# A change to a kernel

A Trainium2 kernel in Tile for eight cores. Each change is traced through the code before it is run; then its result is given, and at the end why.

## The inputs

From the reference program:

~~~python
D_MODEL = 2048
BATCH = 1
SEQ = 512
DEPTH = 1
D_SSD = D_MODEL // 2
D_ATT = D_MODEL // 4
D_SC = D_MODEL // 4
D_MIX = D_SSD + D_ATT + D_SC
SSD_HEAD_DIM = 64
SSD_HEADS = D_SSD // SSD_HEAD_DIM
SSD_GROUPS = 2
SSD_HEADS_PER_GROUP = SSD_HEADS // SSD_GROUPS
SSD_STATE = 128
SSD_CONV = 4
SSD_CHUNK = 128
SSD_CONV_DIM = D_SSD + 2 * SSD_GROUPS * SSD_STATE
ATT_HEAD_DIM = 64
ATT_HEADS = D_ATT // ATT_HEAD_DIM
IDX_HEADS = 8
IDX_DIM = 64
TOPK_MAX = 256
Q_BLOCK = 128
REL_BUCKETS = 32
REL_MAX_DIST = 128
SC_GROUPS = 8
SC_CONV = 3
D_FF = 5632
FFN_CONV = 3
NORM_EPS = 1e-6
IN_SIZES = (D_SSD, SSD_CONV_DIM, SSD_HEADS,
            D_ATT, D_ATT, D_ATT,
            IDX_HEADS * IDX_DIM, IDX_DIM, IDX_HEADS,
            D_SC, D_SC, D_SC)
D_IN_PROJ = (D_SSD + SSD_CONV_DIM + SSD_HEADS + 3 * D_ATT
             + IDX_HEADS * IDX_DIM + IDX_DIM + IDX_HEADS + 3 * D_SC)
kernel_name = "hybrid_ssd_dsa_shortconv_block"
~~~

The reference program's inputs, by name, type and shape, before any split over the cores:

~~~text
x: bfloat16 [1, 512, 2048]
norm_mix: bfloat16 [1, 2048]
w_in: bfloat16 [1, 2048, 6232]
ssd_conv_w: bfloat16 [1, 4, 1536]
ssd_conv_b: bfloat16 [1, 1536]
ssd_dt_bias: bfloat16 [1, 16]
ssd_a_log: bfloat16 [1, 16]
ssd_d: bfloat16 [1, 16]
ssd_norm: bfloat16 [1, 1024]
att_q_norm: bfloat16 [1, 64]
att_k_norm: bfloat16 [1, 64]
rel_bias: bfloat16 [32, 8]
sc_conv_w: bfloat16 [1, 3, 512]
w_out: bfloat16 [1, 2048, 2048]
norm_ffn: bfloat16 [1, 2048]
ffn_w_gate: bfloat16 [1, 2048, 5632]
ffn_w_up: bfloat16 [1, 2048, 5632]
ffn_conv_w: bfloat16 [1, 3, 5632]
ffn_w_down: bfloat16 [1, 5632, 2048]
~~~

## The kernel

This version passes the check below.

~~~python
import contextlib
import math
import ml_dtypes
import numpy as np
import concourse.bass as bass
import concourse.tile as tile
from concourse import mybir
BF = mybir.dt.bfloat16
F32 = mybir.dt.float32
ACTF = mybir.ActivationFunctionType
ALU = mybir.AluOpType
AX = mybir.AxisListType
GROUPS = [list(range(8))]
ALL = ("core_a", "core_b", "hbm")
EPS = 1e-6
NEG = -1e30
O_Z, O_XS, O_B, O_C, O_DT = 0, 1024, 2048, 2304, 2560
O_Q, O_K, O_V, O_QI, O_KI, O_W = 2576, 3088, 3600, 4112, 4624, 4688
O_SB, O_SC, O_SH = 4696, 5208, 5720
def input_shard_spec():
    return {
        "ssd_dt_bias": (None, ALL),
        "ssd_a_log": (None, ALL),
        "ssd_d": (None, ALL),
        "ssd_norm": (None, ALL),
        "rel_bias": (None, ALL),
        "sc_conv_w": (None, None, ALL),
        "ffn_w_gate": (None, None, ALL),
        "ffn_w_up": (None, None, ALL),
        "ffn_conv_w": (None, None, ALL),
    }
def _bucket(n):
    n = np.maximum(n, 0)
    large = 16 + (
        np.log(np.maximum(n, 16).astype(np.float32) / np.float32(16)) / np.float32(math.log(8.0)) * np.float32(16)
    ).astype(np.int32)
    return np.where(n < 16, n, np.minimum(large, 31))
def _bf(a):
    return np.ascontiguousarray(a, dtype=np.float32).astype(ml_dtypes.bfloat16)
def _constants(nc):
    c = {}
    p = np.arange(128)
    wide = np.zeros((128, 1200), np.float32)
    wide[:, 0:128] = np.eye(128)
    wide[:, 176:304] = (p[:, None] <= p[None, :])
    wide[:, 304:432] = (p[:, None] // 64 == p[None, :] // 64) / 64.0
    wide[:, 432:560] = 1.0
    wide[:96, 128:176] = (np.arange(96)[:, None] % 48 == np.arange(48)[None, :])
    wide[:, 560:688] = np.eye(128)[::-1]
    wide[:, 688:816] = np.eye(128) * NEG
    wide[0:4, 816:944] = 1.0 / 512
    wide[4:8, 944:1072] = 1.0 / 512
    wide[0:8, 1072:1200] = 1.0 / 2048
    c["bfc"] = nc.inline_tensor(_bf(wide), name="c_bf")
    m2 = np.zeros((128, 129), np.float32)
    m2[:, 0:128] = (p[:, None] % 64 == p[None, :] % 64)
    m2[:, 128] = EPS
    c["m2"] = nc.inline_tensor(m2, name="c_m2")
    f = np.zeros((128, 144), np.float32)
    f[:, 0:128] = (p[:, None] <= p[None, :])
    for r in range(96):
        for h in range(8):
            f[r, 128 + h] = float(h % 2 == r // 48)
    for r in range(96):
        for h in range(2):
            for b in range(4):
                f[r, 136 + 4 * h + b] = float(r % 32 == 2 * b + h)
    c["f32c"] = nc.inline_tensor(f, name="c_f32")
    oh = np.zeros((32, 512), np.float32)
    dist = 511 - np.arange(512)
    oh[_bucket(dist), np.arange(512)] = 1.0
    c["onehot"] = nc.inline_tensor(_bf(oh), name="c_onehot")
    m = np.zeros((8, 48, 512), np.float32)
    for core in range(8):
        for b in range(3):
            for i in range(16):
                q = 128 * (b + 1) + 16 * core + i
                m[core, b * 16 + i, q + 1:] = NEG
    c["cmask"] = nc.inline_tensor(_bf(m.reshape(8 * 48, 512)), name="c_cmask")
    return c
def kernel(tc, ins, outs):
    nc = tc.nc
    con = _constants(nc)
    pid = nc.sync.partition_id()
    grp = pid // 4
    pid_v = nc.vector.partition_id()
    V, S, G, T = nc.vector, nc.scalar, nc.gpsimd, nc.tensor
    stack = contextlib.ExitStack()
    P = stack.enter_context(tc.sbuf_pool(name="persist", bufs=1))
    psum = stack.enter_context(tc.psum_pool(name="psum", bufs=1))
    x = ins["x"][0]
    win = ins["w_in"][0].rearrange("(k p) c -> p k c", p=128)
    info = {
        False: mybir.DependencyInfo(mybir.DependencyClass.NoSync, mybir.DependencyReason.DATA),
        True: mybir.DependencyInfo(mybir.DependencyClass.Sync, mybir.DependencyReason.DATA),
    }
    def after(later, *earlier, sync=False):
        for e in earlier:
            tc.add_manual_dep(later.ins, e.ins.name, info[sync], reason="order")
        return later
    dma = nc.sync.dma_start
    bulk = []
    def load(out, in_, gate=None):
        d = dma(out=out, in_=in_)
        if len(bulk) >= 3:
            after(d, bulk[-3], sync=True)
        if gate is not None:
            after(d, gate, sync=True)
        bulk.append(d)
        return d
    bfc = P.tile([128, 1200], BF, name="bfc")
    m2c = P.tile([128, 129], F32, name="m2c")
    f32c = P.tile([128, 144], F32, name="f32c")
    sm = P.tile([128, 21], BF, name="sm")
    smf = P.tile([128, 21], F32, name="smf")
    sm2 = P.tile([128, 20], BF, name="sm2")
    smf2 = P.tile([128, 20], F32, name="smf2")
    x1g = P.tile([128, 2, 8, 512], BF, name="x1g")
    ss2r = P.tile([128, 8, 4], F32, name="ss2r")
    wg = P.tile([128, 16, 640], BF, name="wg")
    wu = P.tile([128, 16, 640], BF, name="wu")
    w5 = P.tile([128, 16, 128], BF, name="w5")
    wo = P.tile([128, 16, 256], BF, name="wo")
    x1T = P.tile([128, 2, 512], BF, name="x1T")
    ident, trib, blk, ones, dup48, flip, negI = (
        bfc[:, 0:128], bfc[:, 176:304], bfc[:, 304:432], bfc[:, 432:560], bfc[0:96, 128:176],
        bfc[:, 560:688], bfc[:, 688:816])
    epsc = m2c[:, 128:129]
    trif = f32c[:, 0:128]
    stack.enter_context(tc.manual_schedule(engines={mybir.EngineType.PE, mybir.EngineType.SP, mybir.EngineType.Pool, mybir.EngineType.Activation}))
    grp_pe = nc.tensor.partition_id() // 4
    phase1 = contextlib.ExitStack()
    A = phase1.enter_context(tc.sbuf_pool(name="phase1", bufs=1))
    scratch = phase1.enter_context(tc.tile_pool(name="dram", bufs=1, space=bass.MemoryType.DRAM))
    NB = {"acc": 4, "s": 2, "t": 2}
    def bank(tag, shape, dt=F32):
        return psum.tile(shape, dt, tag=tag, bufs=NB[tag], name="ps_" + tag)
    def f2k(shape, name):
        return A.tile(shape, F32, name=name, tag="f2k", bufs=5)
    pre0 = S.preload_act_table_set("natural_log_exp_and_others")
    G.memset(sm[:], 0.0)
    sc = A.tile([128, 256], F32, name="sc")
    sf = A.tile([128, 256], F32, name="sf")
    thr = A.tile([128, 1], F32, name="thr")
    cnt = A.tile([128, 1], F32, name="cnt")
    for a, v in ((sc, NEG), (sf, NEG), (thr, 0.0), (cnt, 0.0)):
        G.memset(a[:], v)
    grow = A.tile([1, 640], BF, name="grow")
    G.memset(grow[:], NEG)
    G.memset(sm2[:], 0.0)
    da3 = A.tile([128, 3, 32], F32, name="da3")
    G.memset(da3[:], 0.0)
    hT = A.tile([128, 4, 8, 256], BF, name="hT")
    qir = A.tile([64, 8, 48], BF, name="qir")
    kir = A.tile([72, 8, 64], BF, name="kir")
    dtr = A.tile([128, 8, 16], F32, name="dtr")
    bcr = A.tile([128, 4, 512], BF, name="bcr")
    mkr = A.tile([128, 3, 512], BF, name="mkr")
    ysr = A.tile([128, 8, 512], BF, name="ysr")
    ssr = A.tile([128, 8, 4], F32, name="ssr")
    m2r = A.tile([128, 8, 512], BF, name="m2r")
    def e4k(shape, dt, name):
        return A.tile(shape, dt, name=name, tag="e4k", bufs=3)
    xg = e4k([128, 2, 1024], BF, "xg")
    xo, gB = xg[:, 0], xg[:, 1]
    sh = e4k([128, 2, 1024], BF, "sh")
    sq, hh = sh[:, 0], sh[:, 1]
    for h in range(2):
        dma(out=xo[64 * h:64 * h + 64].rearrange("t (q c) -> t q c", q=4),
            in_=x[bass.ds(pid * 64, 64), :].rearrange("t (q h c) -> t h q c", q=4, h=2)[:, h])
    dma(out=m2c[:], in_=con["m2"][:, :])
    for h in range(2):
        dma(out=gB[64 * h:64 * h + 64].rearrange("t (q c) -> t q c", q=4),
            in_=ins["norm_mix"][0:1, :].rearrange("o (q h c) -> o h q c", q=4, h=2)[:, h].to_broadcast([64, 4, 256]))
    dma(out=bfc[:, 0:176], in_=con["bfc"][:, 0:176])
    cc = tc.collective(
        replica_groups=GROUPS,
        shared_outs=[hT[:], qir[:], kir[:], dtr[:], bcr[:], mkr[:], ysr[:], ssr[:], m2r[:], x1g[:], ss2r[:]],
        sems=18,
    )
    cstack = contextlib.ExitStack()
    cc = cstack.enter_context(cc)
    sem = list(cc.sems)
    def send(n, out, in_, wait=True, acquire=None, **kw):
        cc.remote_dma_broadcast_einops(out, in_, remote_sem=sem[n], **kw)
        if wait:
            arrive(n, acquire if acquire is not None else out)
    def arrive(n, acquire):
        cc.wait_inc(sem[n], 16, acquire=[acquire])
    def wload(name, cols, gate=None, parts=1):
        w = A.tile([128, 16, sum(n for _, n in cols)], BF, name=name, tag="w", bufs=3)
        st = 16 // parts
        for i in range(parts):
            ks = slice(st * i, st * i + st)
            o = 0
            for off, n in cols:
                load(w[:, ks, o:o + n], win[:, ks, off if isinstance(off, slice) else bass.ds(off, n)], gate=gate)
                o += n
        return w
    wQ = wload("wQ", [(O_QI + pid * 64, 64), (O_V + pid * 64, 64)])
    sx = A.tile([128, 2], F32, name="sx")
    S.activation(sq[:, 0:512], xo[:, 0:512], ACTF.Square, accum_out=sx[:, 0:1])
    V.scalar_tensor_tensor(sq[:, 512:1024], xo[:, 512:1024], 1.0, xo[:, 512:1024], ALU.mult, ALU.mult, accum_out=sx[:, 1:2])
    pss = bank("s", [128, 1])
    for i in range(2):
        T.matmul(pss[:], lhsT=m2c[:, 0:128], rhs=sx[:, i:i + 1], start=(i == 0), stop=(i == 1))
    rst = A.tile([128, 1], F32, name="rst")
    S.activation(rst[:], pss[:], ACTF.Ln, bias=epsc, scale=1.0 / 2048)
    S.activation(rst[:], rst[:], ACTF.Exp, scale=-0.5)
    hS = A.tile([128, 4, 4, 64], BF, name="hS")
    for q in range(4):
        cs = slice(256 * q, 256 * q + 256)
        V.scalar_tensor_tensor(hh[:, cs], xo[:, cs], rst[:], gB[:, cs], ALU.mult, ALU.mult)
        tph = bank("t", [128, 2, 128], BF)
        for j in range(2):
            T.transpose(tph[:, j, :], hh[:, 256 * q + 128 * j:256 * q + 128 * j + 128], ident)
        hv = hS[:, q].rearrange("p (h j) t -> p h j t", h=2)
        cp = [(V.tensor_copy if h else S.copy)(hv[:, h], tph[:, :, 64 * h:64 * h + 64]) for h in range(2)]
        send((0, 1, 16, 17)[q], hT[:, q], hS[:, q].rearrange("p k t -> p (k t)"), wait=False, repeat="R p f -> S p R f")
    for q in range(4):
        arrive((0, 1, 16, 17)[q], hT[:, q])
    gate = cp[1]
    relb = A.tile([32, 1], BF, name="relb")
    onehot = A.tile([32, 512], BF, name="onehot")
    cmask = A.tile([48, 512], BF, name="cmask")
    dtb = A.tile([128, 2], BF, name="dtb")
    alog = A.tile([128, 2], BF, name="alog")
    scv = ins["ssd_conv_w"][0].rearrange("t c -> c t")
    sbv = ins["ssd_conv_b"].rearrange("o c -> c o")
    wX = A.tile([128, 16, 128], BF, name="wX", tag="w", bufs=3)
    after(dma(out=relb[:], in_=ins["rel_bias"][:, :]), gate, sync=True)
    after(dma(out=onehot[:], in_=con["onehot"][:, :]), gate, sync=True)
    load(wX[:, 0:8, :], win[:, 0:8, bass.ds(O_XS + pid * 128, 128)], gate=gate)
    wK = wload("wK", [(slice(O_KI, O_KI + 72), 72)], gate=gate)
    load(wX[:, 8:16, :], win[:, 8:16, bass.ds(O_XS + pid * 128, 128)])
    wT = A.tile([128, 16, 16], BF, name="wT")
    def hk(k):
        return hT[:, k // 4, :, 64 * (k % 4):64 * (k % 4) + 64]
    def proj(w, m, acc=None, ks=(0, 16)):
        if acc is None:
            acc = bank("acc", [128, 512])
        for k in range(*ks):
            T.matmul(acc[:m], lhsT=w[:, k, :], rhs=hk(k), start=(k == 0), stop=(k == 15))
        return acc
    accQ = proj(wQ, 128)
    aS = A.tile([64, 8, 48], BF, name="aS")
    aSi = S.copy(aS[:].rearrange("p s (b i) -> p b s i", b=3), accQ[0:64].rearrange("p (b s i) -> p b s i", b=4, s=8)[:, 1:4])
    load(wT[:], win[:, :, O_DT:O_DT + 16])
    dma(out=f32c[:], in_=con["f32c"][:, :])
    dma(out=cmask[:], in_=con["cmask"][bass.ds(pid * 48, 48), :])
    for o, c in ((0, pid * 128), (4, 1024 + grp * 128), (8, 1280 + grp * 128)):
        dma(out=sm[:, o:o + 4], in_=scv[bass.ds(c, 128), :])
    for j, off in ((1, 1024 + grp * 128), (2, 1280 + grp * 128), (0, pid * 128)):
        dma(out=sm[:, 12 + j:13 + j], in_=sbv[bass.ds(off, 128), :])
    dma(out=dtb[:], in_=ins["ssd_dt_bias"][0:1, :].to_broadcast([128, 2]))
    dma(out=alog[:], in_=ins["ssd_a_log"][0:1, :].to_broadcast([128, 2]))
    send(2, qir[:], aS[:], wait=False, rearrange="R p S f -> S p R f")
    accX = proj(wX, 128, ks=(0, 8))
    kps = bank("s", [72, 64])
    for k in range(16):
        T.matmul(kps[:], lhsT=wK[:, k, :], rhs=hS[:, k // 4, k % 4, :], start=(k == 0), stop=(k == 15))
    kS = A.tile([72, 64], BF, name="kS")
    kSi = S.copy(kS[:], kps[:])
    send(14, kir[:], kS[:], wait=False, repeat="R p f -> S p R f")
    arrive(2, qir[:])
    arrive(14, kir[:])
    vT = A.tile([128, 512], BF, name="vT", tag="u3", bufs=1)
    V.tensor_copy(vT[64:128, :], accQ[64:128])
    tv = bank("t", [128, 4, 64], BF)
    for c in range(4):
        T.transpose(tv[:, c, :], vT[64:128, 128 * c:128 * c + 128], ident[64:128, 64:128])
    vt = A.tile([128, 4, 64], BF, name="vt")
    S.copy(vt[:], tv[:])
    rps = bank("s", [1, 512])
    T.matmul(rps[:], lhsT=relb[:], rhs=onehot[:], start=True, stop=True)
    S.copy(grow[:, 0:512], rps[:])
    proj(wX, 128, accX, (8, 12))
    dtp = bank("s", [64, 16])
    for k in range(16):
        T.matmul(dtp[:], lhsT=hS[:, k // 4, k % 4, :], rhs=wT[:, k, :], start=(k == 0), stop=(k == 15))
    dS = A.tile([128, 16], F32, name="dS")
    S.copy(dS[0:64], dtp[:])
    dSi = S.copy(dS[64:128], dtp[:])
    proj(wX, 128, accX, (12, 16))
    xpre = A.tile([128, 512], BF, name="xpre", tag="u1", bufs=1)
    wZ = A.tile([128, 16, 128], BF, name="wZ", tag="w", bufs=3)
    for hf, g_ in enumerate((kSi, dSi)):
        load(wZ[:, 8 * hf:8 * hf + 8, :], win[:, 8 * hf:8 * hf + 8, bass.ds(O_Z + pid * 128, 128)], gate=g_)
    wD = A.tile([128, 16, 128], BF, name="wD", tag="w", bufs=3)
    for s_ in range(4):
        load(wD[:, :, 16 * s_:16 * s_ + 16], win[:, :, bass.ds(O_B + 128 * s_ + pid * 16, 16)])
    load(wD[:, :, 64:128], win[:, :, bass.ds(O_SH + pid * 64, 64)])
    dma(out=bfc[:, 176:1200], in_=con["bfc"][:, 176:1200])
    wC = wload("wC", [(O_Q + pid * 64, 64), (O_K + pid * 64, 64)])
    wS = wload("wS", [(O_SB + pid * 64, 64), (O_SC + pid * 64, 64)])
    dma(out=sm[64:128, 18:21], in_=ins["sc_conv_w"][0].rearrange("t c -> c t"))
    dma(out=sm[0:64, 17:18], in_=ins["att_q_norm"].rearrange("o d -> d o"))
    dma(out=sm[64:128, 17:18], in_=ins["att_k_norm"].rearrange("o d -> d o"))
    for h in range(2):
        dma(out=sm[64 * h:64 * h + 64, 15:16], in_=ins["ssd_d"][0:1, h:h + 1].to_broadcast([64, 1]))
    dma(out=sm[:, 16:17], in_=ins["ssd_norm"].rearrange("o c -> c o"))
    xc = A.tile([128, 4, 256], BF, name="xc")
    for ct in range(2):
        load(xc[:, :, 128 * ct:128 * ct + 128], x[:, bass.ds(1024 * ct + pid * 128, 128)].rearrange("(b p) c -> p b c", p=128))
    dma(out=sm2[:, 0:2], in_=ins["norm_ffn"][0].rearrange("(t q) -> q t", t=2)[bass.ds(pid * 128, 128), :])
    wout = ins["w_out"][0]
    for ct in range(2):
        cs, cd = slice(128 * ct, 128 * ct + 128), bass.ds(1024 * ct + pid * 128, 128)
        load(wo[:, 0:8, cs], wout[0:1024, cd].rearrange("(k p) c -> p k c", p=128))
        load(wo[0:64, 8:16, cs], wout[1024:1536, cd].rearrange("(k p) c -> p k c", p=64))
        load(wo[64:128, 8:16, cs], wout[1536:2048, cd].rearrange("(k p) c -> p k c", p=64))
    S.copy(xpre[:], accX[:])
    w2 = A.tile([72, 2, 48], BF, name="w2")
    ownw = kir[64:72].rearrange("p r t -> p (r t)").rearrange("p (b s i) -> p b s i", b=4, s=8)[:, 1:4, bass.ds(pid_v, 1), :]
    for d in range(2):
        V.tensor_copy(w2[64:72, d].rearrange("p (b o i) -> p b o i", b=3, o=1), ownw)
    w8 = A.tile([96, 4, 2], F32, name="w8")
    wse = A.tile([96, 4], F32, name="wse")
    lw = A.tile([96, 4, 48], BF, name="lw")
    kix = kir[0:64].rearrange("p r t -> p (r t)")
    rel = e4k([96, 4, 512], BF, "rel")
    for j in range(4):
        rp = bank("s" if j % 2 else "t", [96, 512])
        T.matmul(rp[:], lhsT=qir[:, 2 * j:2 * j + 2, :].rearrange("p a t -> p (a t)"), rhs=kix, start=True, stop=True)
        if j == 3:
            V.tensor_scalar(rel[:, j, :], rp[:], 0.0, None, ALU.max)
        else:
            S.activation(rel[:, j, :], rp[:], ACTF.Relu)
        if j == 1:
            wps = bank("s", [96, 8])
            T.matmul(wps[:], lhsT=w2[64:72].rearrange("p d t -> p (d t)"), rhs=ident[64:72, 64:72], start=True, stop=True)
            V.tensor_tensor(w8[:].rearrange("p j e -> p (j e)"), wps[:], f32c[0:96, 128:136], ALU.mult)
            V.tensor_reduce(wse[:], w8[:], AX.X, ALU.add)
            V.tensor_tensor(lw[:], dup48[:, None, :].to_broadcast([96, 4, 48]), wse[:, :, None].to_broadcast([96, 4, 48]), ALU.mult)
    diag = A.tile([128, 15, 128], BF, name="diag")
    def mkdiag(o, so, n):
        G.tensor_tensor(diag[:, o:o + n, :], ident[:, None, :].to_broadcast([128, n, 128]), sm[:, so:so + n, None].to_broadcast([128, n, 128]), ALU.mult)
    mkdiag(0, 0, 4)
    send(15, dtr[:], dS[:], repeat="R p f -> S p R f")
    mkdiag(4, 4, 8)
    G.tensor_copy(smf[:, 12:15], sm[:, 12:15])
    scp = bank("acc", [48, 512])
    T.matmul(scp[:], lhsT=ident[0:48, 0:48], rhs=cmask[:], start=True, stop=False)
    for j in range(4):
        T.matmul(scp[:], lhsT=lw[:, j, :], rhs=rel[:, j, :], start=False, stop=(j == 3))
    for h in range(2):
        sci = S.copy(sc[64:112, :], scp[:, 256:512]) if h else V.tensor_copy(sc[0:48, :], scp[:, 0:256])
    dt = A.tile([128, 4, 2], F32, name="dt")
    t1 = A.tile([128, 4, 2], F32, name="t1")
    acol = A.tile([128, 2], F32, name="acol")
    for u in range(2):
        ps = slice(64 * u, 64 * u + 64)
        V.tensor_tensor(dt[ps], dtr[ps, u::2, bass.ds(2 * pid_v, 2)], dtb[ps, None, :].to_broadcast([64, 4, 2]), ALU.add)
    t1i = V.scalar_tensor_tensor(t1[:], dt[:], -1.0, dt[:], ALU.mult, ALU.min)
    acoli = S.activation(acol[:], alog[:], ACTF.Exp)
    S.activation(t1[:], t1[:], ACTF.Exp)
    lni = S.activation(t1[:], t1[:], ACTF.Ln, bias=1.0)
    V.scalar_tensor_tensor(dt[:], dt[:], 0.0, t1[:], ALU.max, ALU.add)
    da = A.tile([128, 4, 2], F32, name="da")
    dai = V.scalar_tensor_tensor(da[:], dt[:], -1.0, acol[:, None, :].to_broadcast([128, 4, 2]), ALU.mult, ALU.mult)
    after(acoli, sci)
    for h in range(2):
        sfi = S.copy(sf[64 * h:64 * h + 48, :], scp[:, 256 * h:256 * h + 256])
        after(sfi, lni)
    def conv_mm(j, src):
        acc = bank("acc", [128, 512])
        for i, d in enumerate((0, 1, 2, 3)):
            T.matmul(acc[:, d:512], lhsT=diag[:, 4 * j + 3 - d, :], rhs=src(512 - d), start=(i == 0), stop=(i == 3))
        return acc
    def conv_silu(j, acc, name):
        o = A.tile([128, 512], BF, name=name)
        S.activation(o[:], acc[:], ACTF.Silu, bias=smf[:, 12 + j:13 + j])
        return o
    acvX = conv_mm(0, lambda n: xpre[:, 0:n])
    xvf = f2k([128, 512], "xvf")
    S.copy(xvf[:], acvX[:])
    accZ = proj(wZ, 128, ks=(0, 6))
    G.tensor_copy(da3[:, :, 0:8], da[:].rearrange("p c h -> p (c h)")[:, None, :].to_broadcast([128, 3, 8]))
    aps = bank("s", [128, 4, 2])
    T.matmul(aps[:].rearrange("p c h -> p (c h)"), lhsT=trif, rhs=da[:].rearrange("p c h -> p (c h)"), start=True, stop=True)
    arow = bank("s", [96, 128])
    T.matmul(arow[:], lhsT=da3[:].rearrange("p a b -> p (a b)"), rhs=trif, start=True, stop=True)
    acs = A.tile([128, 4, 2], F32, name="acs")
    S.copy(acs[:], aps[:])
    rowf = A.tile([96, 128], F32, name="rowf")
    S.copy(rowf[:], arow[:])
    rs = A.tile([96, 128], BF, name="rs")
    G.tensor_copy(rs[:], rowf[:])
    G.tensor_tensor(rowf[0:64], rowf[0:64], rs[0:64], ALU.subtract)
    G.tensor_copy(rs[0:64], rowf[0:64])
    G.tensor_tensor(rowf[0:32], rowf[0:32], rs[0:32], ALU.subtract)
    G.tensor_copy(rs[0:32], rowf[0:32])
    XT = conv_silu(0, xvf, "XT")
    proj(wZ, 128, accZ, (6, 16))
    zs = A.tile([128, 512], BF, name="zs")
    S.activation(zs[:], accZ[:], ACTF.Silu)
    tx = bank("t", [128, 4, 128], BF)
    for c in range(4):
        T.transpose(tx[:, c, :], XT[:, 128 * c:128 * c + 128], ident)
    xdt = A.tile([128, 8, 64], BF, name="xdt")
    txs = f2k([128, 512], "txs")
    S.copy(txs[:], tx[:].rearrange("p c d -> p (c d)"))
    S.preload_act_table_set("natural_log_exp_and_others")
    accD = proj(wD, 128, ks=(0, 8))
    Eh = A.tile([128, 2, 512], BF, name="Eh")
    Lh = A.tile([128, 2, 512], BF, name="Lh")
    ecol = A.tile([128, 2, 4], F32, name="ecol")
    def decay(h):
        ab = bank("s", [128, 512])
        T.matmul(ab[:], lhsT=ones[0:96], rhs=Rb[:, 4 * h:4 * h + 4, :].rearrange("p c l -> p (c l)"), start=True, stop=True)
        S.activation(Eh[:, h, :], ab[:], ACTF.Exp)
        sg = f2k([128, 512], "sg")
        for c in range(4):
            S.activation(sg[:, 128 * c:128 * c + 128], ab[:, 128 * c:128 * c + 128], ACTF.Relu, bias=acs[:, c, h:h + 1], scale=-1.0)
        S.activation(Lh[:, h, :], sg[:], ACTF.Exp, scale=-1.0)
    Rb = e4k([96, 8, 128], BF, "Rb")
    def spread(h):
        G.tensor_tensor(Rb[:, 4 * h:4 * h + 4, :], rs[:, None, :].to_broadcast([96, 4, 128]), f32c[0:96, 136 + 4 * h:140 + 4 * h, None].to_broadcast([96, 4, 128]), ALU.mult)
    spread(0)
    spread(1)
    G.tensor_tensor(xdt[:], txs[:].rearrange("p (a d) -> p a d", d=64), dt[:].rearrange("p c h -> p (c h)")[:, :, None].to_broadcast([128, 8, 64]), ALU.mult)
    gd = scratch.tile([1, 640], BF, name="gd")
    nc.gpsimd.dma_start(out=gd[:], in_=grow[:])
    Tz = A.tile([128, 512], BF, name="Tz")
    gda = gd[:]
    dma(out=Tz[:], in_=bass.AP(gda.tensor, gda.offset, [[1, 128], [1, 512]]))
    decay(0)
    proj(wD, 128, accD, (8, 16))
    bcs = A.tile([64, 512], BF, name="bcs", tag="u2", bufs=1)
    S.copy(bcs[:], accD[0:64])
    send(3, bcr[:], bcs[:], wait=False, repeat="R (s i) f -> S (R i) s f", sizes={"s": 4, "i": 16})
    shs = A.tile([128, 512], BF, name="shs")
    decay(1)
    G.tensor_copy(ecol[:], Eh[:].rearrange("p h (c l) -> p h c l", c=4)[:, :, :, 127])
    for h in range(2):
        G.tensor_tensor(Lh[:, h, :].rearrange("p (c l) -> p c l", c=4), Lh[:, h, :].rearrange("p (c l) -> p c l", c=4), trib[:, None, :].to_broadcast([128, 4, 128]), ALU.mult)
    xdd = A.tile([128, 4, 2, 64], BF, name="xdd")
    Lv = Lh[:].rearrange("p h (c l) -> p h c l", c=4)
    for h in range(2):
        G.tensor_tensor(xdd[:, :, h, :], xdt[:].rearrange("p (c h) d -> p c h d", h=2)[:, :, h, :], Lv[:, h, :, 127:128].to_broadcast([128, 4, 64]), ALU.mult)
    G.tensor_copy(smf[:, 15:21], sm[:, 15:21])
    qkf = A.tile([64, 1], F32, name="qkf")
    G.tensor_scalar(qkf[:], smf[0:64, 17:18], 0.125, None, ALU.mult)
    arrive(3, bcr[:])
    S.copy(shs[64:128], accD[64:128])
    accC = proj(wC, 128, ks=(0, 11))
    best = A.tile([128, 128], F32, name="best")
    for r in range(16):
        bs = best[0:112, 8 * r:8 * r + 8]
        mx = V.max(bs, sc[0:112, :])
        if r in (1, 2):
            after(mx, (t1i, dai)[r - 1])
        if r < 15:
            V.match_replace(sc[0:112, :], bs, sc[0:112, :], -3e38)
    bB = A.tile([48, 128], F32, name="bB")
    V.tensor_copy(bB[:], best[64:112, :])
    mm_ = A.tile([48, 128], F32, name="mm_")
    V.tensor_tensor(mm_[:], best[0:48, :], bB[:, ::-1], ALU.max)
    V.tensor_reduce(thr[0:48], mm_[:], AX.X, ALU.min)
    V.tensor_copy(thr[64:112], thr[0:48])
    eq = A.tile([112, 256], BF, name="eq")
    ecnt = A.tile([112, 1], F32, name="ecnt")
    pre = A.tile([112, 256], F32, name="pre")
    mk = A.tile([112, 256], BF, name="mk")
    V.tensor_scalar(mm_[:], mm_[:], thr[0:48], 0.0, ALU.is_equal, ALU.add, accum_out=cnt[0:48])
    V.tensor_scalar(eq[:], sf[0:112], thr[0:112], 0.0, ALU.is_equal, ALU.add, accum_out=ecnt[:])
    V.tensor_tensor(cnt[64:112], cnt[0:48], ecnt[0:48], ALU.subtract)
    prei = V.tensor_tensor_scan(pre[:], eq[:], eq[:], 0.0, ALU.add, ALU.max)
    V.scalar_tensor_tensor(eq[:], pre[:], cnt[0:112], eq[:], ALU.is_le, ALU.mult)
    mki = V.scalar_tensor_tensor(mk[:], sf[0:112], thr[0:112], eq[:], ALU.is_le, ALU.subtract)
    bsrc = lambda s0: (lambda n: bcr[:, bass.ds(grp_pe + s0, 1), 0:n].rearrange("p s t -> p (s t)"))
    acvB = conv_mm(1, bsrc(0))
    acvC = conv_mm(2, bsrc(2))
    proj(wC, 128, accC, (11, 14))
    BT = conv_silu(1, acvB, "BT")
    CT = conv_silu(2, acvC, "CT")
    tb = bank("t", [128, 4, 128], BF)
    for c in range(3):
        T.transpose(tb[:, c, :], BT[:, 128 * c:128 * c + 128], ident)
    proj(wC, 128, accC, (14, 16))
    Bt = A.tile([128, 3, 128], BF, name="Bt")
    S.copy(Bt[:], tb[:, 0:3, :])
    S.preload_act_table_set("natural_log_exp_and_others")
    cbp = bank("s", [128, 4, 128])
    for c in range(4):
        ts = slice(128 * c, 128 * c + 128)
        T.matmul(cbp[:, c, :], lhsT=BT[:, ts], rhs=CT[:, ts], start=True, stop=True)
    cbm = A.tile([128, 4, 128], BF, name="cbm")
    qsq = A.tile([128, 512], BF, name="qsq", tag="u3", bufs=1)
    S.activation(qsq[:], accC[:], ACTF.Square)
    cbi = S.copy(cbm[:], cbp[:])
    kc = f2k([128, 512], "kc")
    S.activation(kc[64:128], accC[64:128], ACTF.Copy, scale=smf[64:128, 17:18])
    gw = ins["ffn_w_gate"][0].rearrange("(k p) c -> p k c", p=128)
    uw = ins["ffn_w_up"][0].rearrange("(k p) c -> p k c", p=128)
    def early(hf, which, gate):
        ks = slice(8 * hf, 8 * hf + 8)
        for w, v in which:
            load(w[:, ks, 0:256], v[:, ks, 0:256], gate=gate)
    for h in range(2):
        G.tensor_tensor(Eh[:, h, :], CT[:], Eh[:, h, :], ALU.mult)
    Ch = Eh
    Gh = A.tile([128, 2, 512], BF, name="Gh")
    for h in range(2):
        (G if h else V).tensor_tensor(Gh[:, h, :], cbm[:].rearrange("p c l -> p (c l)"), Lh[:, h, :], ALU.mult)
    mkdiag(12, 18, 3)
    for h in range(2):
        ks = slice(256 * h, 256 * h + 256)
        cc.remote_dma_broadcast_einops(mkr[:, :, ks], mk[64 * h:64 * h + 48, :], remote_sem=sem[4], repeat="R (b i) f -> S (R i) b f", sizes={"b": 3, "i": 16})
    stp = bank("s", [128, 3, 128])
    for c in range(3):
        T.matmul(stp[:, c, :], lhsT=Bt[:, c, :], rhs=xdd[:, c].rearrange("p h d -> p (h d)"), start=True, stop=True)
    hst = A.tile([128, 3, 128], F32, name="hst")
    hbf = A.tile([128, 3, 128], BF, name="hbf")
    hst0 = V.tensor_copy(hst[:, 0, :], stp[:, 0, :])
    for c in (1, 2):
        for h in range(2):
            hs = slice(64 * h, 64 * h + 64)
            V.scalar_tensor_tensor(hst[:, c, hs], hst[:, c - 1, hs], ecol[:, h, c:c + 1], stp[:, c, hs], ALU.mult, ALU.add)
    hbfi = V.tensor_copy(hbf[:], hst[:])
    after(prei, hbfi)
    accS = proj(wS, 128, ks=(0, 6))
    qps = bank("s", [128, 512])
    T.matmul(qps[:], lhsT=blk, rhs=qsq[:], start=True, stop=True)
    proj(wS, 128, accS, (6, 10))
    m2 = A.tile([128, 512], BF, name="m2")
    yps = bank("s", [128, 512])
    for h in range(2):
        hs = slice(64 * h, 64 * h + 64)
        for c in range(4):
            ts = slice(128 * c, 128 * c + 128)
            T.matmul(yps[hs, ts], lhsT=xdt[:, 2 * c + h, :], rhs=Gh[:, h, ts], start=True, stop=(c == 0))
            if c:
                T.matmul(yps[hs, ts], lhsT=hbf[:, c - 1, hs], rhs=Ch[:, h, ts], start=False, stop=True)
    qr = f2k([128, 512], "qr")
    S.activation(qr[:], qps[:], ACTF.Ln, bias=epsc)
    S.activation(qr[:], qr[:], ACTF.Exp, scale=-0.5)
    yf = f2k([128, 512], "yf")
    yf0 = V.scalar_tensor_tensor(yf[:], XT[:], smf[:, 15:16], yps[:], ALU.mult, ALU.add)
    yfi = V.tensor_tensor(yf[:], yf[:], zs[:], ALU.mult)
    ysq = A.tile([128, 512], BF, name="ysq")
    ysg = A.tile([128, 512], BF, name="ysg")
    kn = A.tile([64, 512], BF, name="kn")
    G.tensor_tensor(kn[:], kc[64:128], qr[64:128], ALU.mult)
    G.tensor_copy(smf2[:, 0:2], sm2[:, 0:2])
    cc.wait_inc(sem[4], 32, acquire=[mkr[:]])
    qn = A.tile([64, 512], BF, name="qn")
    qni = V.scalar_tensor_tensor(qn[:], accC[0:64], qkf[:], qr[0:64], ALU.mult, ALU.mult)
    after(qni, mki)
    early(0, ((wg, gw),), qni)
    after(yf0, qni)
    proj(wS, 128, accS, (10, 16))
    sbs = A.tile([128, 512], BF, name="sbs", tag="u2", bufs=1)
    scs = A.tile([128, 512], BF, name="scs", tag="u1", bufs=1)
    scm = A.tile([128, 512], BF, name="scm")
    S.copy(scs[64:128], accS[64:128])
    S.activation(ysg[:], yf[:], ACTF.Copy, scale=smf[:, 16:17])
    G.tensor_tensor(scm[64:128], scs[64:128], shs[64:128], ALU.mult)
    send(5, ysr[:], ysg[:], wait=False, repeat="R p f -> S p R f")
    lps = {}
    for b in range(4):
        nk = 128 * (b + 1)
        lps[b] = bank("acc", [128, 512])
        T.matmul(lps[b][:, :nk], lhsT=qn[:, 128 * b:128 * b + 128], rhs=kn[:, :nk], start=True, stop=False)
        T.matmul(lps[b][:, :nk], lhsT=flip, rhs=Tz[:, 384 - 128 * b:512], start=False, stop=(b == 0))
        if b:
            T.matmul(lps[b][:, :nk], lhsT=negI, rhs=mkr[:, b - 1, :nk], start=False, stop=True)
    pes, sums, nms = [], [], []
    for b in range(4):
        nk = 128 * (b + 1)
        nm = A.tile([128, 1], F32, name=f"nm{b}")
        nms.append(V.tensor_reduce(nm[:], lps[b][:, :nk], AX.X, ALU.max, negate=True))
        if b == 0:
            after(nms[0], yfi)
        pe = f2k([128, 512], "pe")
        sm_ = A.tile([128, 1], F32, name=f"sm{b}")
        S.activation(pe[:, :nk], lps[b][:, :nk], ACTF.Exp, bias=nm[:], accum_out=sm_[:])
        if b == 0:
            S.copy(sbs[64:128], accS[0:64])
        if b == 1:
            S.activation(ysq[:], yf[:], ACTF.Square)
        pes.append(pe)
        sums.append(sm_)
    pts, vlast = {}, [nms[1]]
    def order(i):
        after(i, vlast[0])
        vlast[0] = i
        return i
    def pbar(b):
        nk = 128 * (b + 1)
        order(V.reciprocal(sums[b][:], sums[b][:]))
        pb = A.tile([128, 512], BF, name=f"pb{b % 2}")
        order(V.tensor_scalar(pb[:, :nk], pes[b][:, :nk], sums[b][:], None, ALU.mult))
        return pb
    def transp(b, pb, cp=None):
        tp = bank("t", [128, 4, 128], BF)
        for c in range(b + 1):
            T.transpose(tp[:, c, :], pb[:, 128 * c:128 * c + 128], ident)
        pts[b] = A.tile([128, 4, 128], BF, name=f"pt{b % 2}")
        if b < 2:
            order(V.tensor_copy(pts[b][:, 0:b + 1, :], tp[:, 0:b + 1, :]))
        else:
            S.copy(pts[b][:, 0:b + 1, :], tp[:, 0:b + 1, :])
    def pv(b):
        for c in range(b + 1):
            T.matmul(ops_[:, 128 * b:128 * b + 128], lhsT=vt[:, c, :], rhs=pts[b][:, c, :], start=(c == 0), stop=(c == b))
    def put(th):
        ts = slice(256 * th, 256 * th + 256)
        cpi = S.copy(m2[0:64, ts], ops_[:, ts])
        send(7 + th, m2r[:, :, ts], m2[:, ts], wait=False, repeat="R p f -> S p R f")
        early(1, (((wg, gw), (wu, uw))[th],), cpi)
    ssg = A.tile([128, 2, 4], F32, name="ssg")
    rg = A.tile([128, 2, 4], F32, name="rg")
    ybs = {}
    comb = A.tile([128, 4, 256], BF, name="comb")
    def yb(b, gs):
        if b not in ybs:
            ybs[b] = bank("acc", [128, 2, 256])
        for g in gs:
            for k in range(4 * g, 4 * g + 4):
                T.matmul(ybs[b][:, g, :], lhsT=ysr[:, k, 128 * b:128 * b + 128], rhs=wo[:, k, :], start=(k == 4 * g), stop=(k == 4 * g + 3))
    def ycomb(*bs):
        ts_ = {}
        for b in bs:
            ts_[b] = f2k([128, 256], "t")
            order(V.scalar_tensor_tensor(ts_[b][:], ybs[b][:, 0, :], rg[:, 0, b:b + 1], xc[:, b, :], ALU.mult, ALU.add))
        for b in bs:
            order(V.scalar_tensor_tensor(comb[:, b, :], ybs[b][:, 1, :], rg[:, 1, b:b + 1], ts_[b][:], ALU.mult, ALU.add))
    pb0 = pbar(0)
    pb0i = vlast[0]
    order(nms[2])
    pb1 = pbar(1)
    order(nms[3])
    early(0, ((wu, uw),), pb0i)
    transp(0, pb0)
    scc = bank("s", [128, 512])
    for i, d in enumerate((0, 1, 2)):
        T.matmul(scc[64:128, d:512], lhsT=diag[64:128, 14 - d, 64:128], rhs=scm[64:128, 0:512 - d], start=(i == 0), stop=(i == 2))
    ysp = bank("s", [128, 4])
    for b in range(4):
        T.matmul(ysp[:, b:b + 1], lhsT=ysq[:, 128 * b:128 * b + 128], rhs=ones[:, 0:1], start=True, stop=True)
    yss = A.tile([128, 4], F32, name="yss")
    pb2 = pbar(2)
    order(V.tensor_copy(yss[:], ysp[:]))
    send(6, ssr[:], yss[:], repeat="R p f -> S p R f")
    transp(1, pb1)
    transp(2, pb2)
    ops_ = bank("s", [64, 512])
    pv(0)
    pv(1)
    order(V.tensor_tensor(m2[64:128, :], scc[64:128], sbs[64:128], ALU.mult))
    pb3 = pbar(3)
    put(0)
    arrive(5, ysr[:])
    yb(0, (0, 1))
    transp(3, pb3)
    yb(1, (0,))
    order(V.tensor_reduce(ssg[:], ssr[:].rearrange("p (g r) b -> p g b r", g=2), AX.X, ALU.add))
    S.activation(rg[:], ssg[:], ACTF.Ln, bias=epsc, scale=1.0 / 512)
    S.activation(rg[:], rg[:], ACTF.Exp, scale=-0.5)
    pv(2)
    pv(3)
    put(1)
    yb(1, (1,))
    ycomb(0, 1)
    x1oq = e4k([128, 2, 2, 512], BF, "x1oq")
    x1o, x1q = x1oq[:, 0], x1oq[:, 1]
    accs = {}
    def oproj(th, cts=(0, 1)):
        ts = slice(256 * th, 256 * th + 256)
        for ct in cts:
            cs = slice(128 * ct, 128 * ct + 128)
            acc = bank("acc", [128, 256])
            for k in range(8, 16):
                T.matmul(acc[:], lhsT=wo[:, k, cs], rhs=m2r[:, k - 8, ts], start=(k == 8), stop=(k == 15))
                if k == 14:
                    for b in range(2):
                        T.matmul(acc[:, 128 * b:128 * b + 128], lhsT=comb[:, 2 * th + b, cs], rhs=ident, start=False, stop=False)
            x1i = V.tensor_scalar(x1o[:, ct, ts], acc[:], smf2[:, ct:ct + 1], None, ALU.mult)
            send(9 + 2 * th + ct, x1g[:, ct, :, ts], x1o[:, ct, ts], wait=False, repeat="R p f -> S p R f")
            S.activation(x1q[:, ct, ts], acc[:], ACTF.Square)
            S.copy(x1T[:, ct, ts], acc[:])
        return x1i
    arrive(7, m2r[:, :, 0:256])
    yb(2, (0, 1))
    oproj(0, (0,))
    ycomb(2)
    yb(3, (0, 1))
    ycomb(3)
    oproj(0, (1,))
    arrive(8, m2r[:, :, 256:512])
    x1i = oproj(1)
    def mm(acc, w, ct, th=None):
        ts = slice(0, 512) if th is None else slice(256 * th, 256 * th + 256)
        for r in range(8):
            T.matmul(acc[:, ts], lhsT=w(8 * ct + r), rhs=x1g[:, ct, r, ts], start=(ct == 0 and r == 0), stop=(ct == 1 and r == 7))
    def wsel(w, j):
        return lambda k: w[:, k, 128 * j:128 * j + 128]
    def arrived(th, ct):
        cc.wait_inc(sem[9 + 2 * th + ct], 16, acquire=[x1g[:, ct, :, 256 * th:256 * th + 256]])
    acc01 = {j: (bank("acc", [128, 512]), bank("acc", [128, 512])) for j in range(2)}
    todo01 = [(acc01[j][i], wsel((wg, wu)[i], j)) for j in range(2) for i in range(2)]
    def late(hf, gate):
        ks = slice(4 * hf, 4 * hf + 4)
        load(wg[:, ks, 256:640], gw[:, ks, 256:640], gate=gate)
        load(wu[:, ks, 256:640], uw[:, ks, 256:640], gate=gate)
    gdma = lambda out, in_: after(dma(out=out, in_=in_), x1i, sync=True)
    fv = ins["ffn_conv_w"][0].rearrange("t c -> c t")
    for i in range(3):
        gdma(out=sm2[:, 2 + i:17 + i:3], in_=fv[0:640, i].rearrange("(j p) -> p j", p=128))
    gdma(out=sm2[0:64, 17:20], in_=fv[640:704, :])
    G.tensor_copy(smf2[:, 2:20], sm2[:, 2:20])
    late(0, x1i)
    late(1, x1i)
    arrived(0, 0)
    for a, w in todo01:
        mm(a, w, 0, 0)
    s2p = bank("s", [128, 4])
    for b in range(4):
        for ct in range(2):
            T.matmul(s2p[:, b:b + 1], lhsT=x1q[:, ct, 128 * b:128 * b + 128], rhs=ones[:, 0:1], start=(ct == 0), stop=(ct == 1))
    s2 = A.tile([128, 4], F32, name="s2")
    s2i = S.copy(s2[:], s2p[:])
    send(13, ss2r[:], s2[:], wait=False, repeat="R p f -> S p R f")
    late(2, s2i)
    late(3, s2i)
    for hf in range(2):
        ks = slice(8 * hf, 8 * hf + 8)
        load(w5[:, ks, 0:64], gw[:, ks, 640:704])
        load(w5[:, ks, 64:128], uw[:, ks, 640:704])
    for th, ct in ((0, 1), (1, 0), (1, 1)):
        arrived(th, ct)
    cc.wait_inc(sem[13], 16, acquire=[ss2r[:]])
    cstack.close()
    phase1.close()
    B = stack.enter_context(tc.sbuf_pool(name="phase2", bufs=1, reuse_waits="tile"))
    wd = B.tile([128, 44, 256], BF, name="wd")
    wdma = lambda out, in_: after(dma(out=out, in_=in_), s2i, sync=True)
    wdv = ins["ffn_w_down"][0].rearrange("(r c) n -> c r n", r=8)
    wd5 = ins["ffn_w_down"][0].rearrange("(r c) n -> r c n", r=8)
    halves = [(slice(128 * ct, 128 * ct + 128), bass.ds(1024 * ct + pid * 128, 128)) for ct in range(2)]
    for j in range(5):
        for cs, cd in halves:
            wdma(out=wd[:, 8 * j:8 * j + 8, cs], in_=wdv[128 * j:128 * j + 128, :, cd])
    for s_ in range(4):
        for cs, cd in halves:
            wdma(out=wd[:, 40 + s_, cs], in_=wd5[:, 640 + 16 * s_:656 + 16 * s_, cd])
    actr = [B.tile([128, 8, 512], BF, name=f"actr{j}") for j in range(5)]
    actr.append(B.tile([128, 4, 512], BF, name="actr5"))
    F = [B.tile([128, 2, 8, 128], BF, name=f"F{b}") for b in range(4)]
    cc = stack.enter_context(tc.collective(
        replica_groups=GROUPS, shared_outs=[a[:] for a in actr] + [f[:] for f in F], sems=12))
    sem = list(cc.sems)
    gpads = [B.tile([128, 514], BF, name=f"gpad{i}") for i in range(2)]
    for gpad in gpads:
        G.memset(gpad[:, 0:2], 0.0)
    r2 = B.tile([128, 512], F32, name="r2")
    r2t = B.tile([128, 4], F32, name="r2t")
    r2h = B.tile([128, 4], BF, name="r2h")
    r2l = B.tile([128, 4], F32, name="r2l")
    rd = B.tile([128, 2, 4, 128], BF, name="rd")
    V.tensor_reduce(r2t[:], ss2r[:].rearrange("p r b -> p b r"), AX.X, ALU.add)
    S.activation(r2t[:], r2t[:], ACTF.Ln, bias=epsc, scale=1.0 / 2048)
    S.activation(r2t[:], r2t[:], ACTF.Exp, scale=-0.5)
    V.tensor_copy(r2h[:], r2t[:])
    V.tensor_tensor(r2l[:], r2t[:], r2h[:], ALU.subtract)
    for a, rv in enumerate((r2h, r2l)):
        V.tensor_tensor(rd[:, a], ident[:, None, :].to_broadcast([128, 4, 128]), rv[:, :, None].to_broadcast([128, 4, 128]), ALU.mult)
    def gate_up(js):
        acc, todo = {}, []
        for j in js:
            if j < 2:
                acc[j] = acc01[j]
            elif j < 5:
                acc[j] = (bank("acc", [128, 512]), bank("acc", [128, 512]))
                todo += [(acc[j][0], wsel(wg, j)), (acc[j][1], wsel(wu, j))]
            else:
                acc[j] = (bank("acc", [128, 512]),)
                todo += [(acc[j][0], wsel(w5, 0))]
        if js[0] == 0:
            todo = todo01
            for th in range(2):
                for ct in range(2):
                    if th == 0 and ct == 0:
                        continue
                    if th and ct:
                        r2p = bank("s", [128, 512])
                        for a in range(2):
                            T.matmul(r2p[:], lhsT=ones, rhs=rd[:, a].rearrange("p b t -> p (b t)"), start=(a == 0), stop=(a == 1))
                        S.copy(r2[:], r2p[:])
                    for a, w in todo:
                        mm(a, w, ct, th)
        else:
            for a, w in todo:
                for ct in range(2):
                    mm(a, w, ct)
        for j in js:
            n = 128 if j < 5 else 64
            gps = acc[j][0][0:n]
            ups = acc[j][1][0:n] if j < 5 else acc[j][0][64:128]
            gpad = gpads[j % 2]
            V.tensor_tensor(gpad[0:n, 2:514], gps, r2[0:n], ALU.mult)
            ga = B.tile([128, 512], F32, name=f"ga{j % 2}")
            fc = smf2[:, 2 + 3 * j:5 + 3 * j]
            V.tensor_scalar(ga[0:n], gpad[0:n, 0:512], fc[0:n, 0:1], None, ALU.mult)
            for i in (1, 2):
                V.scalar_tensor_tensor(ga[0:n], gpad[0:n, i:i + 512], fc[0:n, i:i + 1], ga[0:n], ALU.mult, ALU.add)
            gs = B.tile([128, 512], BF, name=f"gs{j % 2}")
            S.activation(gs[0:n], ga[0:n], ACTF.Silu)
            us = B.tile([128, 512], BF, name=f"us{j % 2}")
            V.tensor_tensor(us[0:n], ups, r2[128 - n:128], ALU.mult)
            ac = B.tile([128, 512], BF, name=f"ac{j % 3}")
            V.tensor_tensor(ac[0:n], us[0:n], gs[0:n], ALU.mult)
            if j < 5:
                cc.remote_dma_broadcast_einops(actr[j][:], ac[:], remote_sem=sem[j], repeat="R p f -> S p R f")
            else:
                cc.remote_dma_broadcast_einops(actr[j][:], ac[0:64], remote_sem=sem[j], repeat="R (s i) f -> S (R i) s f", sizes={"s": 4, "i": 16})
    gate_up((0, 1))
    for j in range(2, 6):
        gate_up((j,))
    for j in range(6):
        cc.wait_inc(sem[j], 16, acquire=[actr[j][:]])
    op = [bank("s" if b < 2 else "t", [128, 256]) for b in range(3)]
    op3 = [bank(tag, [128, 128]) for tag in ("t", "acc")]
    out = outs[0][0]
    outq = []
    def sent(dst, src, rows, cols, pat, **kw):
        sm_ = sem[6 + len(outq)]
        cc.remote_dma_broadcast_einops(dst, src, remote_sem=sm_, repeat=pat, **kw)
        outq.append((sm_, dst, rows, cols))
    def chain(acc, bs, cts, js, n):
        for j in js:
            for r in range(8 if j < 5 else 4):
                T.matmul(acc[:], lhsT=actr[j][:, r, bs], rhs=wd[:, 8 * j + r, 128 * cts[0]:128 * cts[0] + n], start=(j == 0 and r == 0), stop=(j == 5 and r == 3))
                if j == 0 and r == 0:
                    for i, ct in enumerate(cts):
                        T.matmul(acc[:, 128 * i:128 * i + 128], lhsT=x1T[:, ct, bs], rhs=ident, start=False, stop=False)
    def down(b, js):
        bs = slice(128 * b, 128 * b + 128)
        chain(op[b], bs, (0, 1), js, 256)
        if js[-1] == 5:
            fb = B.tile([128, 256], BF, name=f"fb{b}")
            (V.tensor_copy if b % 2 else S.copy)(fb[:], op[b][:])
            sent(F[b][:], fb[:], bs, slice(0, 2048), "R p (t f) -> S p t R f", sizes={"t": 2})
    def last(ct, n):
        chain(op3[ct], slice(384, 512), (ct,), range(6), 128)
        fb = B.tile([128, 128], BF, name=f"fb3{ct}")
        S.copy(fb[:], op3[ct][:])
        for p in range(0, 128, n):
            sent(F[3][p:p + n, ct], fb[p:p + n], slice(384 + p, 384 + p + n), slice(1024 * ct, 1024 * ct + 1024), "R p f -> S p R f")
    down(0, range(5))
    down(1, range(5))
    down(0, (5,))
    down(1, (5,))
    down(2, range(6))
    last(0, 128)
    last(1, 64)
    for i, (sm_, dst, rows, cols) in enumerate(outq):
        cc.wait_inc(sm_, 16, acquire=[dst])
        o = out[rows, cols]
        if i < 3:
            o = o.rearrange("p (t r c) -> p t r c", t=2, r=8)
        else:
            o = o.rearrange("p (r c) -> p r c", r=8)
        nc.sync.dma_start(out=o, in_=dst)
    stack.close()
~~~

## The check

Each version is built for the chip and then run in the instruction-level simulator with its race detector on. The run must end, and the outputs must be finite and agree with the reference within bounds. A version can fail by a data race, a semaphore race, a deadlock, NaN or inf, wrong values, a read of memory that it has not written, or a refusal by the build. The simulator fills memory that was never written with NaN and refuses most reads of bytes that still belong to an earlier tile. Tile gives a tile its slot at its first write; tiles of one tag take their slots in the order in which the code first writes them, while other ready work may be reordered; a deadlock over slots is found when the kernel is built.

## Change 1, to the kernel above

~~~diff
--- before.py
+++ after.py
@@ -248,12 +248,6 @@
     load(wT[:], win[:, :, O_DT:O_DT + 16])
     dma(out=f32c[:], in_=con["f32c"][:, :])
     dma(out=cmask[:], in_=con["cmask"][bass.ds(pid * 48, 48), :])
-    for o, c in ((0, pid * 128), (4, 1024 + grp * 128), (8, 1280 + grp * 128)):
-        dma(out=sm[:, o:o + 4], in_=scv[bass.ds(c, 128), :])
-    for j, off in ((1, 1024 + grp * 128), (2, 1280 + grp * 128), (0, pid * 128)):
-        dma(out=sm[:, 12 + j:13 + j], in_=sbv[bass.ds(off, 128), :])
-    dma(out=dtb[:], in_=ins["ssd_dt_bias"][0:1, :].to_broadcast([128, 2]))
-    dma(out=alog[:], in_=ins["ssd_a_log"][0:1, :].to_broadcast([128, 2]))
     send(2, qir[:], aS[:], wait=False, rearrange="R p S f -> S p R f")
     accX = proj(wX, 128, ks=(0, 8))
     kps = bank("s", [72, 64])
@@ -261,6 +255,14 @@
         T.matmul(kps[:], lhsT=wK[:, k, :], rhs=hS[:, k // 4, k % 4, :], start=(k == 0), stop=(k == 15))
     kS = A.tile([72, 64], BF, name="kS")
     kSi = S.copy(kS[:], kps[:])
+    wZ = A.tile([128, 16, 128], BF, name="wZ", tag="w", bufs=3)
+    load(wZ[:, 0:8, :], win[:, 0:8, bass.ds(O_Z + pid * 128, 128)], gate=kSi)
+    for o, c in ((0, pid * 128), (4, 1024 + grp * 128), (8, 1280 + grp * 128)):
+        dma(out=sm[:, o:o + 4], in_=scv[bass.ds(c, 128), :])
+    for j, off in ((1, 1024 + grp * 128), (2, 1280 + grp * 128), (0, pid * 128)):
+        dma(out=sm[:, 12 + j:13 + j], in_=sbv[bass.ds(off, 128), :])
+    dma(out=dtb[:], in_=ins["ssd_dt_bias"][0:1, :].to_broadcast([128, 2]))
+    dma(out=alog[:], in_=ins["ssd_a_log"][0:1, :].to_broadcast([128, 2]))
     send(14, kir[:], kS[:], wait=False, repeat="R p f -> S p R f")
     arrive(2, qir[:])
     arrive(14, kir[:])
@@ -283,9 +285,7 @@
     dSi = S.copy(dS[64:128], dtp[:])
     proj(wX, 128, accX, (12, 16))
     xpre = A.tile([128, 512], BF, name="xpre", tag="u1", bufs=1)
-    wZ = A.tile([128, 16, 128], BF, name="wZ", tag="w", bufs=3)
-    for hf, g_ in enumerate((kSi, dSi)):
-        load(wZ[:, 8 * hf:8 * hf + 8, :], win[:, 8 * hf:8 * hf + 8, bass.ds(O_Z + pid * 128, 128)], gate=g_)
+    load(wZ[:, 8:16, :], win[:, 8:16, bass.ds(O_Z + pid * 128, 128)], gate=dSi)
     wD = A.tile([128, 16, 128], BF, name="wD", tag="w", bufs=3)
     for s_ in range(4):
         load(wD[:, :, 16 * s_:16 * s_ + 16], win[:, :, bass.ds(O_B + 128 * s_ + pid * 16, 16)])
@@ -339,12 +339,6 @@
     send(15, dtr[:], dS[:], repeat="R p f -> S p R f")
     mkdiag(4, 4, 8)
     G.tensor_copy(smf[:, 12:15], sm[:, 12:15])
-    scp = bank("acc", [48, 512])
-    T.matmul(scp[:], lhsT=ident[0:48, 0:48], rhs=cmask[:], start=True, stop=False)
-    for j in range(4):
-        T.matmul(scp[:], lhsT=lw[:, j, :], rhs=rel[:, j, :], start=False, stop=(j == 3))
-    for h in range(2):
-        sci = S.copy(sc[64:112, :], scp[:, 256:512]) if h else V.tensor_copy(sc[0:48, :], scp[:, 0:256])
     dt = A.tile([128, 4, 2], F32, name="dt")
     t1 = A.tile([128, 4, 2], F32, name="t1")
     acol = A.tile([128, 2], F32, name="acol")
@@ -352,16 +346,21 @@
         ps = slice(64 * u, 64 * u + 64)
         V.tensor_tensor(dt[ps], dtr[ps, u::2, bass.ds(2 * pid_v, 2)], dtb[ps, None, :].to_broadcast([64, 4, 2]), ALU.add)
     t1i = V.scalar_tensor_tensor(t1[:], dt[:], -1.0, dt[:], ALU.mult, ALU.min)
-    acoli = S.activation(acol[:], alog[:], ACTF.Exp)
-    S.activation(t1[:], t1[:], ACTF.Exp)
+    S.activation(acol[:], alog[:], ACTF.Exp)
+    t1e = S.activation(t1[:], t1[:], ACTF.Exp)
     lni = S.activation(t1[:], t1[:], ACTF.Ln, bias=1.0)
     V.scalar_tensor_tensor(dt[:], dt[:], 0.0, t1[:], ALU.max, ALU.add)
     da = A.tile([128, 4, 2], F32, name="da")
     dai = V.scalar_tensor_tensor(da[:], dt[:], -1.0, acol[:, None, :].to_broadcast([128, 4, 2]), ALU.mult, ALU.mult)
-    after(acoli, sci)
-    for h in range(2):
-        sfi = S.copy(sf[64 * h:64 * h + 48, :], scp[:, 256 * h:256 * h + 256])
-        after(sfi, lni)
+    scp = bank("acc", [48, 512])
+    T.matmul(scp[:], lhsT=ident[0:48, 0:48], rhs=cmask[:], start=True, stop=False)
+    for j in range(4):
+        T.matmul(scp[:], lhsT=lw[:, j, :], rhs=rel[:, j, :], start=False, stop=(j == 3))
+    V.tensor_copy(sc[0:48, :], scp[:, 0:256])
+    sci = S.copy(sc[64:112, :], scp[:, 256:512])
+    after(t1e, sci)
+    for h in range(2):
+        after(S.copy(sf[64 * h:64 * h + 48, :], scp[:, 256 * h:256 * h + 256]), lni)
     def conv_mm(j, src):
         acc = bank("acc", [128, 512])
         for i, d in enumerate((0, 1, 2, 3)):
@@ -448,8 +447,8 @@
     for r in range(16):
         bs = best[0:112, 8 * r:8 * r + 8]
         mx = V.max(bs, sc[0:112, :])
-        if r in (1, 2):
-            after(mx, (t1i, dai)[r - 1])
+        if r in (0, 1):
+            after(mx, (t1i, dai)[r])
         if r < 15:
             V.match_replace(sc[0:112, :], bs, sc[0:112, :], -3e38)
     bB = A.tile([48, 128], F32, name="bB")
~~~

### Trace

1. The hunks in order.
 - Hunks 1 and 2: the small loads into `sm[:, 0:15]`, `dtb` and `alog` move below `kSi`, and ahead of them come the `wZ` allocation (tag `w`, 3 slots) and its first half load, gated by `kSi`.
 - Hunk 3: the old `wZ` allocation and loop go; the second half, k = 8..15, stays in place with gate `dSi`.
 - Hunks 4 and 5: the `scp` block (tag `acc`, matmuls, copies to `sc`) moves below the `dt`/`t1`/`da` block. The edge `after(acoli, sci)` becomes `after(t1e, sci)`.
 - Hunk 6: `V.max` trips 0 and 1, in place of 1 and 2, get edges from `t1i` and `dai`.

2. `wZ` slot. First writes under tag `w` are wQ, wX, wK, wZ, wD, wC, wS both before and after, since `wX[:, 0:8]` is loaded before `wK`. wZ therefore takes wQ's slot, whose reader is `accQ = proj(wQ, 128)`. On PE that precedes `accX` trips 0..7 and `kps`, so the gate `kSi`, which reads `kps`, also lies behind it. wD takes wX's slot after `proj(wX, 128, accX, (12, 16))`, as it did. No new slot and no bytes are added. Closed.

3. Can SP block on `kSi` while `kSi` needs something later on SP? `kSi` needs `kps`, which needs wK and `hS`. PE reaches it after accQ and accX trips 0..7, needing wQ, `wX[:, 0:8]` and hT. All those loads and the hT sends stand earlier in the code. `send(2, ...)` is earlier too, and `send(14, ...)` needs `kS` in any case. No cycle here.

4. The `bulk` chain. `load` waits for `bulk[-3]`. The sequence stays ..., wX second half, wT, wZ half 0, wZ half 1, wD. The first wZ load waits on the third-last bulk load, which is earlier on SP. wZ half 1 is still gated by `dSi`, and the name `wZ` is bound before that line. Its readers, `proj(wZ, 128, ks=(0, 6))` and then 6..15, follow both loads. Closed by the tile dependencies.

5. Small loads. `G.memset(sm[:], 0.0)` comes first in the code; the writes to `sm[:, 0:12]` and `sm[:, 12:15]` come before `mkdiag(0, 0, 4)`, `mkdiag(4, 4, 8)` and the copy to `smf`. `dtb` and `alog` are written before the `dt` add and `acol`. The moved loads still precede every reader, so no unwritten read arises.

6. `scp` bank. The `acc` sequence is accQ, accX, scp, acvX, accZ. The `dt` block takes no bank and has no PE instruction, so both the slot order and PE order hold. `start=True` with `cmask` opens the group and four accumulating matmuls follow; the last is j = 3. `lw` and `rel` are complete earlier in the code. Each of the three ACT copies and one DVE copy reads after the group through tile dependencies. `sc` rows 0..47 come from columns 0..255 and rows 64..111 from 256..511, unchanged. Values hold.

7. DVE edges. `mx` at r = 0 must follow `t1i`, which needs `dt`, hence `dtr` and `dtb`; none of these need the sort. At r = 1 it must follow `dai`, which needs `acol` and `lni` on ACT. Neither needs `V.max` output. Trips 2..15 have no edge. By themselves these are acyclic; the sort also reads `sc`, hence waits for `sci`.

8. ACT order. The kernel enters `tc.manual_schedule(engines={... PE, ... SP, ... Pool, ... Activation})`, so ACT appears to be an engine whose instructions keep the written order; only DVE is left off. Written ACT order before: `sci`, `acoli`, t1 Exp, `lni`, two `sf` copies. Edge `after(acoli, sci)` ran forward there, as did `after(sfi, lni)`.

9. Written ACT order after: acol Exp, `t1e`, `lni`, `sci`, `sf` copy h = 0, `sf` copy h = 1. The new line is `after(t1e, sci)`. The helper is `tc.add_manual_dep(later.ins, e.ins.name, ...)`, so `later` is `t1e` and `earlier` is `sci`: `t1e` must follow an instruction written two places below it on the same engine. Does something make a backward edge harmless?

10. Backward edges exist elsewhere: `after(prei, hbfi)`, `after(yf0, qni)` and `order(nms[2])` after the `pbar(0)` work. Every instruction in those is on VectorE, the one compute engine absent from the list, where reordering can honour them. No backward edge between two ACT instructions occurs in the earlier version. The listing thus separates the two cases, and the new edge lands on the held side.

11. Following it: the next ACT instruction after acol is `t1e`; it cannot be placed until `sci` is. `sci` stands behind `lni`, which stands behind `t1e` and also reads its `t1`. The written order gives t1e → lni → sci, and the edge gives sci → t1e. This is a cycle independent of timing. The Trainium skill states ScalarE's queue is strict FIFO, so the chip's queue does not reorder once an order is fixed. Downstream, `sf`, `sc` rows 64..111, the sort and `da` would all stay unissued.

12. The doubt: the body of `manual_schedule` is not printed. If it let ACT reorder, `sci` would only need `scp`, which needs nothing from `t1e`, and the graph would be acyclic; steps 2 to 7 show no other fault. The forward edges on ACT in the old code would be redundant under a held order, which slightly weakens step 8.

13. Weighing: the slot, gate, bank and value checks close. The one open fault is the `t1e`/`sci` cycle on ACT, certain on every schedule if the listed engines keep written order. The forecast is a deadlock, most likely found while the schedule is built.

Verdict before the run: it deadlocks (chance of passing: 20 in 100).

### Result

The version deadlocked.

~~~text
concourse.bass_interp.DeadlockException: Deadlock detected!
Tile wS_336 (needed by I-337, InstDMACopy from kernel.py::104) is waiting for a slot of tag 'w' of pool 'phase1' (bufs=3); all of that tag's slots are held by wC_333, wD_326, wZ_271.
If the tiles on a line above must be live at the same time, raise bufs= for their tag or give some of them another tag.
Core 0, ins I-338, InstDMACopy from kernel.py::104 deadlocked waiting for instruction I-337, InstDMACopy from kernel.py::104 to start in instruction I-338
Core 0, ins I-339, InstDMACopy from kernel.py::296 deadlocked waiting for instruction I-338, InstDMACopy from kernel.py::104 to start in instruction I-339
Core 0, ins I-340, InstDMACopy from kernel.py::297 deadlocked waiting for instruction I-339, InstDMACopy from kernel.py::296 to start in instruction I-340
Core 0, ins I-341, InstDMACopy from kernel.py::298 deadlocked waiting for instruction I-340, InstDMACopy from kernel.py::297 to start in instruction I-341
Core 0, ins I-342, InstDMACopy from kernel.py::300 deadlocked waiting for instruction I-341, InstDMACopy from kernel.py::298 to start in instruction I-342
Core 0, ins I-343, InstDMACopy from kernel.py::300 deadlocked waiting for instruction I-342, InstDMACopy from kernel.py::300 to start in instruction I-343
Core 0, ins I-344, InstDMACopy from kernel.py::301 deadlocked waiting for instruction I-343, InstDMACopy from kernel.py::300 to start in instruction I-344
Core 0, ins I-346, InstDMACopy from kernel.py::104 deadlocked waiting for instruction I-344, InstDMACopy from kernel.py::301 to start in instruction I-346
Core 0, ins I-346, InstDMACopy from kernel.py::104 deadlocked waiting for instruction I-338, InstDMACopy from kernel.py::104 to start in instruction I-346
Core 0, ins I-347, InstDMACopy from kernel.py::104 deadlocked waiting for instruction I-337, InstDMACopy from kernels/tile_own_2
~~~

## Trying a fix

Steps 9 and 11 name the fault: `after(t1e, sci)` closes an ACT cycle. `da` stays unissued, so PE stops at `aps`, short of the last `wZ` reads; `wZ_271` keeps its slot and `wS_336` waits at I-337. Dropping that edge keeps the `dt` block first.

~~~diff
--- before.py
+++ after.py
@@ -359,5 +359,4 @@
     V.tensor_copy(sc[0:48, :], scp[:, 0:256])
     sci = S.copy(sc[64:112, :], scp[:, 256:512])
-    after(t1e, sci)
     for h in range(2):
         after(S.copy(sf[64 * h:64 * h + 48, :], scp[:, 256 * h:256 * h + 256]), lni)
~~~

Without the backward edge, ACT runs `t1e`, `lni`, `sci` and the `sf` copies as written, so `da` reaches `aps` and PE finishes with `wZ`. No value, slot or byte changes. The remaining risk is a second fault hidden so far, in the earlier `wZ` load or in the DVE edges from `t1i` and `dai`; both point to work that does not need the sort, so a pass is likely. Chance of passing: 90 in 100.

The patched version passed the check.

Removing one edge let the whole check pass, so that edge was the fault, and the early `wZ` load and new VectorE edges hide no second one. The patched version was not run on a chip. The patch cures the fault and gives up only the request that `t1e` follow `sci`; the rest of the change stays. The edges from `lni` to the `sf` copies run forward and need no repair; the name `t1e` is now unused.

## Why change 1 failed

Inside the region of `manual_schedule`, an instruction on a listed engine keeps its written place, so a manual edge between two instructions of one such engine in that region must run from an earlier line to a later one. Before the change, `after(acoli, sci)` did, because the `scp` block stood above the `dt` block. After it, `t1e` and `lni` stand above `sci`, so `after(t1e, sci)` runs backward, and no order satisfies both the edge and the written order.

On a chip. The build stops while the instructions are being ordered, so no program exists and nothing reaches a chip.

The trace in hindsight. Step 9 decided it, with step 11 closing the cycle. Step 12's doubt, "If it let ACT reorder", is settled by the two results: with the edge the build deadlocks, and with nothing but the edge removed it passes, so the written order of ScalarE holds. Steps 2 to 7 were right that no other fault stops the version. Step 10's "No backward edge between two ACT instructions" holds for the printed edges of the kernel before the change. Step 2's "wD takes wX's slot" is not shown: `wK`, whose last reader is `kps`, is released before `wX`, and the message does not say which slot `wD` took.

To carry over. When a block moves past a manual dependency on an engine listed in `manual_schedule`, check that, for each edge between two instructions of that engine inside the region, the instruction that must come first still stands above the other. A slot message may name a far tile, so look for what stopped its holders' readers.
